# A change to a kernel

A Trainium2 kernel in raw Bass. Each change is traced through the code before it is run; then its result is given, and at the end why.

## The inputs

From the reference program:

~~~python
D_MODEL = 1024
BATCH = 1
SEQ = 1024
DEPTH = 2
DEC_BATCH = 8
DEC_SEQ = 16
PAST_LEN = 1024
CHUNK = 64
EPS = 1e-6
N_EVEN = (DEPTH + 1) // 2
N_ODD = DEPTH // 2
A_HEADS = 4
A_EXPAND = 128
A_HEAD_DIM = D_MODEL // 8
A_KEY_WIDTH = A_HEADS * A_EXPAND
A_WIDTH = A_HEADS * A_HEAD_DIM
POOL_WINDOWS = (2, 4, 8, 16)
B_GROUPS = len(POOL_WINDOWS)
B_GROUP_DIM = D_MODEL // 8
B_WIDTH = B_GROUPS * B_GROUP_DIM
POOL_HIST = max(POOL_WINDOWS) - 1
AB_IN = 2 * A_KEY_WIDTH + 2 * A_WIDTH + B_WIDTH
AB_OUT = A_WIDTH + B_WIDTH
C_BLOCK = 128
C_GROUPS = 8
C_WIDTH = 2 * D_MODEL
C_GROUP_DIM = C_WIDTH // C_GROUPS
D_FF = 2816
CONV_W = 3
kernel_name = "hgrn2_pool_cmlp_streaming_step"
_drawn_inputs = setup_inputs
def setup_inputs(seed: int = 0) -> dict:
    key = jax.random.key(seed)
    ks = jax.random.split(key, 24)
    f32 = jnp.float32
    def nrm(k, shape, scale):
        return scale * jax.random.normal(k, shape, f32)
    def gain(k, shape):
        return 1.0 + 0.05 * jax.random.normal(k, shape, f32)
    return {
        "x_prompt": nrm(ks[0], (BATCH, SEQ, D_MODEL), 1.0),
        "x_sample": nrm(ks[1], (DEC_BATCH, DEC_SEQ, D_MODEL), 1.0),
        "state_hgrn": nrm(ks[2], (N_EVEN, DEC_BATCH, A_HEADS, A_EXPAND, A_HEAD_DIM), 0.3),
        "state_pool": nrm(ks[3], (N_EVEN, DEC_BATCH, POOL_HIST, B_WIDTH), 1.0),
        "state_ffn_conv": nrm(ks[4], (DEPTH, DEC_BATCH, CONV_W - 1, D_FF), 1.0),
        "norm_mix": gain(ks[5], (DEPTH, D_MODEL)),
        "norm_ffn": gain(ks[6], (DEPTH, D_MODEL)),
        "norm_final": gain(ks[7], (D_MODEL,)),
        "hgrn_lb_logits": nrm(ks[8], (N_EVEN, A_KEY_WIDTH), 0.5),
        "w_in_ab": nrm(ks[9], (N_EVEN, D_MODEL, AB_IN), D_MODEL ** -0.5),
        "hgrn_out_gain": gain(ks[10], (N_EVEN, A_HEAD_DIM)),
        "pool_w": nrm(ks[11], (N_EVEN, B_GROUPS, B_GROUP_DIM, B_GROUP_DIM), B_GROUP_DIM ** -0.5),
        "pool_scale": gain(ks[12], (N_EVEN, B_WIDTH)),
        "w_out_ab": nrm(ks[13], (N_EVEN, AB_OUT, D_MODEL), AB_OUT ** -0.5),
        "w_uv_c": nrm(ks[14], (N_ODD, D_MODEL, 2 * C_WIDTH), D_MODEL ** -0.5),
        "c_ln_gain": gain(ks[15], (N_ODD, C_WIDTH)),
        "c_ln_bias": nrm(ks[16], (N_ODD, C_WIDTH), 0.02),
        "c_ws": nrm(ks[17], (N_ODD, C_GROUPS, C_BLOCK, C_BLOCK), C_BLOCK ** -0.5),
        "c_bs": gain(ks[18], (N_ODD, C_GROUPS, C_BLOCK)),
        "w_out_c": nrm(ks[19], (N_ODD, C_WIDTH, D_MODEL), C_WIDTH ** -0.5),
        "w_in_ffn": nrm(ks[20], (DEPTH, D_MODEL, 2 * D_FF), D_MODEL ** -0.5),
        "ffn_conv_w": nrm(ks[21], (DEPTH, CONV_W, D_FF), CONV_W ** -0.5),
        "ffn_conv_b": nrm(ks[22], (DEPTH, D_FF), 0.02),
        "w_out_ffn": nrm(ks[23], (DEPTH, D_FF, D_MODEL), D_FF ** -0.5),
    }
def setup_inputs(seed=0):
    import zlib
    import numpy as np
    out = dict(_drawn_inputs(seed))
    spreads = {}
    factors = {'state_hgrn': 5.352, 'c_ln_bias': 2.901, 'c_bs': 2.726, 'ffn_conv_b': 4.415}
    for name, (base, spread) in spreads.items():
        noise = np.random.default_rng([zlib.crc32(name.encode()), seed]).standard_normal(out[name].shape)
        drawn = base * np.exp(spread * noise) if base else spread * noise
        out[name] = __import__('jax').numpy.asarray(drawn.astype(out[name].dtype))
    for name, factor in factors.items():
        out[name] = (out[name] * factor).astype(out[name].dtype)
    return out
~~~

## The kernel

This version passes the check below. Parts that the changes do not touch are left out, as marked.

~~~python
from contextlib import ExitStack
import concourse.bass as bass
from concourse import mybir
from concourse.alu_op_type import AluOpType as ALU
F32 = mybir.dt.float32
F32R = mybir.dt.float32r
U8 = mybir.dt.uint8
ACT = mybir.ActivationFunctionType
ds = bass.ds
P = 128
D = 1024
SEQ = 1024
NS, SL = 8, 16
TOK = SEQ + NS * SL
TB = 384
NTB = TOK // TB
NT = TOK // P
KD = D // P
HEADS = 4
POOLW = (2, 4, 8, 16)
HIST = 15
# ... lines 22 to 27 left out
BANKS = 6
LN_ACT = 4
RAWS = 4
V_MIX, V_FFN, V_OUTG, V_PSC, V_LNG, V_LNB, NVEC = 0, 16, 32, 33, 37, 53, 69
class Plan:
    def __init__(self):
        self.piece, self.group, self.tick, self.at = 0, 0, 0, {}
    def add(self, name, pieces, groups, ticks):
        self.at[name] = (self.piece, self.group, self.tick)
# ... lines 37 to 50 left out
HT = TOK // 2
# ... lines 52 to 56 left out
RING = 3
RINGD = 4
M0 = 512 - CH
def build(nc, A, O):
    ctx = ExitStack()
    with ctx:
        def sem(name):
            return ctx.enter_context(nc.semaphore(name))
# ... lines 65 to 85 left out
        acc_free = sem("acc_free")
# ... lines 87 to 123 left out
        logf_ready = sem("logf_ready")
        k_ready = sem("k_ready")
        reset_ready = sem("reset_ready")
        decay_ready = sem("decay_ready")
        diff_ready = sem("diff_ready")
# ... lines 129 to 142 stand in the diff
        eqd_ready = sem("eqd_ready")
        ebl_ready = sem("ebl_ready")
# ... lines 145 to 154 left out
        osq_ready = sem("osq_ready")
# ... lines 156 to 212 left out
        E0 = CV0 + 384
# ... lines 214 to 216 left out
        def at(name, shape, dt, off):
            size = 1
            for s in shape[1:]:
                size *= s
            size *= 1 if dt == U8 else 4
            assert off + size <= EEND, (name, off + size, EEND)
            used[name] = (off, off + size)
            return nc.alloc_sbuf_tensor_at(name, shape, dt, offset=off)
        def slot(k):
            return W0 + k * SLOT
        xh = at("xh", [P, KD, TOK], F32R, XH0)
        xl = at("xl", [P, KD, TOK], F32R, XL0)
        work = at("work", [P, 24, TOK], F32, W0)
# ... lines 230 to 233 left out
        rstd = at("rstd", [P, TOK], F32, RS0)
        ident = at("ident", [P, P], F32, ID0)
        ones = at("ones", [P, P], F32, ON0)
        vec = at("vec", [P, NVEC + 3], F32, CV0)
# ... lines 238 to 250 left out
        ediff = at("ediff", [P, 2, HEADS, P], F32, o); o += 4096
        qsc = at("qsc", [P, 2, HEADS, 64], F32, o); o += 2048
        ksc = at("ksc", [P, 2, HEADS, P], F32, o); o += 4096
        sct = at("sct", [P, HEADS, P], F32, o); o += 2048
        vtok = at("vtok", [P, HEADS, P], F32, o); o += 2048
        ekd = at("ekd", [P, HEADS, P], F32, o); o += 2048
        kdt = at("kdt", [P, HEADS, P], F32, o); o += 2048
        stt = at("stt", [P, HEADS, P], F32, o); o += 2048
        masks = at("masks", [P, 7, 64], U8, o); o += 448
        ebl = at("ebl", [P, HEADS, NS], F32, o); o += 128
        smask = at("smask", [P, NS], F32, o); o += 32
        ebp = at("ebp", [P, 2, HEADS, 1], F32, o); o += 32
# ... lines 263 to 281 stand in the diff
        cv = at("cv", [P, 2, TOK], F32, o); o += 2 * SLOT
        gate = at("gate", [P, 2, TOK], F32, o); o += 2 * SLOT
# ... lines 284 to 369 left out
        ps = [psp[b // 2][:, b % 2 * 512:b % 2 * 512 + 512] for b in range(8)]
# ... lines 371 to 373 left out
        def tbs(tb):
            return slice(tb * TB, (tb + 1) * TB)
# ... lines 376 to 383 left out
        TAIL_D = {0: 5, 1: 0}
# ... lines 385 to 422 left out
        SUMMED_W, SUMMED_Y = (2, 1, 5, 6, 7), (1, 3, 6, 4, 7)
# ... lines 424 to 503 left out
        def pads_of(c):
            pad = (apad_a, apad_b)[c]
            return pad[:, 0:2 + SEQ], pad[:, 2 + SEQ:APW].rearrange("p (q s) -> p q s", q=NS)
        UNITS = (4, 5, 6, 7, 0, 1, 2, 3, 8, 9, 10, 11, 19, 18, 17, 16, 12, 13, 14, 15)
        TILES = (NT - 1,) + tuple(range(NT - 1))
# ... lines 509 to 532 stand in the diff
            return (3 + 3 * (j - BESIDE) + tb) % 4
        MIX_AFTER = tuple((1, 2)[k % 2] for k in range(8)) + (1, 1, 1, 1, 0, 0, 0, 0)
        MIX_FROM = tuple(sum(MIX_AFTER[:k]) for k in range(16))
        def mixed_at(u, k):
            first = MIX_FROM[8 * u + k]
            return range(first, first + MIX_AFTER[8 * u + k])
# ... lines 539 to 816 left out
        def _(pe):
# ... lines 818 to 987 left out
            def beside(j, after):
                for h in range(2):
                    pe.wait_ge(w_high_ready, 2 * j + h + 1)
                    pe.wait_ge(w_low_ready, 2 * j + h + 1)
                    for k in range(4):
                        kk = 4 * h + k
                        for c, (w, r) in enumerate(((wh, xh), (wh, xl), (wl, xh))):
                            first, last = kk == 0 and c == 0, kk == KD - 1 and c == 2
                            for tb in range(NTB):
                                if first:
                                    e = 3 * (j - BESIDE) + tb
                                    pe.wait_ge(acc_free, g0 + ((22, 25, 26, 27)[e] if e < 4 else 24 + e))
# ... lines 1000 to 1006 left out
            def turn_values(p, heads=range(HEADS)):
                for h in heads:
# ... lines 1009 to 1033 stand in the diff
            def outputs(p):
                pe.wait_ge(level_in, FIRST[p + 1])
                pe.wait_ge(eqd_ready, p + 1)
                pe.wait_ge(kdt_ready, p + 1)
                pe.wait_ge(v_ready, past(p))
                pe.wait_ge(state_ready, p)
                for h in range(HEADS):
                    out = ps[4][:, h * P:(h + 1) * P]
                    pe.matmul(out, vtok[:, h, :], sct[:, h, :], start=True, stop=False)
                    mm = pe.matmul(out, stt[:, h, :], eqd(p)[:, h, :], start=False, stop=True)
                mm.then_inc(o_mm, 1)
            def sample_outputs(r):
                pe.wait_ge(level_in, FIRST[1])
                pe.wait_ge(eqd_ready, 1)
                pe.wait_ge(v_ready, r + 1)
                pe.wait_ge(sin_loaded, 16 * HEADS)
                for h in PARTS[r]:
                    out = ps[5][:, h * P:(h + 1) * P]
                    pe.matmul(out, vtok[:, h, :], sct[:, h, :], start=True, stop=False)
                    for q in range(NS):
                        own = slice(q * SL, (q + 1) * SL)
                        mm = pe.matmul(out[:, own], sin_[:, h, q * P:(q + 1) * P], eqd(0)[:, h, own],
                                       start=False, stop=q == NS - 1)
                mm.then_inc(o_mm, 1)
# ... lines 1058 to 1065 left out
            def tail_rows_of(n):
                pe.wait_ge(acc_free, g0 + 3 * (BESIDE + 3 + n) + 3)
# ... lines 1068 to 1071 left out
            def pooled_product(n, tb, bank):
                gi = POOL_ORDER[n]
                pe.wait_ge(pooled_ready, n + 1)
                pe.matmul(ps[bank][:, 0:TB], poolw[:, gi, :], work[:, 16 + gi, tbs(tb)], start=True, stop=True)\
                    .then_inc(pool_mm, 1)
# ... lines 1077 to 1089 stand in the diff
                if kk in (2, 4, 5):
                    level((0, 2, 4, 5).index(kk))
                if kk == 6:
                    turn_keys(0)
            def after_two_heads(kk):
                if kk == 0:
                    pe.wait_ge(acc_free, g0 + 30)
# ... lines 1097 to 1212 left out
            def abo_half(u, n, h, after=None):
                rh, rl = ((oh, ol), (ph, pl))[h]
                pe.wait_ge(w_high_ready, n + 1)
                pe.wait_ge(w_low_ready, n + 1)
                for k in range(4):
                    if u == 0 and h == 0 and k == 0:
                        pe.wait_ge(oh_last, 1)
# ... lines 1220 to 1226 stand in the diff
                    if h == 1 and k == 3:
                        mm.then_inc(pe_tick, 1)
# ... lines 1229 to 1233 left out
            pe.wait_ge(acc_free, g0)
# ... lines 1235 to 1241 left out
            def abo_unit(n, g, sn, sg):
                for h, (rh, rl) in enumerate(((oh, ol), (ph, pl))):
                    pe.wait_ge(w_high_ready, n + h + 1)
                    pe.wait_ge(w_low_ready, n + h + 1)
                    for k in range(4):
                        for c, (w, r) in enumerate(((wh, rh), (wh, rl), (wl, rh))):
                            first, last = h == k == c == 0, h == 1 and k == 3 and c == 2
                            for tb in range(NTB):
# ... lines 1250 to 1256 stand in the diff
                            mm.then_inc(pe_tick, 1)
            for u in range(2, 5):
                abo_unit(n0 + 2 * u, g0 + 3 * u, n0 + 2 * u, g0 + 3 * u)
            def abo_group(d, tb):
                e = 15 + 3 * tb + d - 5
                acc_bank(g0 + e, g0 + e)
                for h, (rh, rl) in enumerate(((oh, ol), (ph, pl))):
                    pe.wait_ge(w_high_ready, n0 + 2 * d + h + 1)
                    pe.wait_ge(w_low_ready, n0 + 2 * d + h + 1)
                    hi, lo = tail_place(0, 2 * (d - 5) + h)
                    for k in range(4):
                        if tb == 2 and d == 5 and h == 0 and k == 3:
# ... lines 1269 to 1275 stand in the diff
                pe.wait_ge(conv_step[l], 9 * FJ)
                pe.wait_ge(d_out, 28 * l + 20)
# ... lines 1278 to 1504 left out
        def _(dve):
            def low(n, s):
                dve.wait_ge(w_high_ready, n + 1)
                dve.tensor_tensor(wl[:, s % 2, :], raw[:, s % RAWS, :], wh[:, s % 2, :].bitcast(F32), ALU.subtract)\
                    .then_inc(w_low_ready, 1)
            def v_low(n):
                c, k = divmod(n - V_N, 8)
                (high, low), place = v_place(c, k)
                dve.wait_ge(w_high_ready, n + 1)
# ... lines 1514 to 1522 stand in the diff
                dve.tensor_tensor(xs[:, d, tbs(tb)], ps[sg % BANKS][:, 0:TB], xs[:, d, tbs(tb)], ALU.add)\
                    .then_inc(acc_free, 1)
            def x_part(g):
                tb, d = divmod(g, KD)
                dve.wait_ge(xh_ready, g + 1)
                dve.tensor_tensor(xl[:, d, tbs(tb)], ps[TURN[g]][:, 0:TB], xh[:, d, tbs(tb)].bitcast(F32),
                                  ALU.subtract).then_inc(xl_ready, 1)
# ... lines 1530 to 1556 left out
            place_rstd(2)
# ... lines 1558 to 1564 stand in the diff
            low(4, 4)
            first_blocks(1, 0, 2)
            first_blocks(1, 1, 4)
# ... lines 1568 to 1614 stand in the diff
                if m >= 2:
                    dve.wait_ge(level_mm, m - 1)
                dve.tensor_tensor(blocks(qsc[:, m % 2], b), blocks(work[:, 0:4, cols(p)], 2 * b)[:, :, :, b:],
                                  blocks(ediff[:, m % 2], 2 * b)[:, :, :, b:], ALU.mult).then_inc(q_scaled, 1)
            def take_diagonal(p):
                dve.wait_ge(diag_mm, p + 1)
                if p:
                    dve.wait_ge(o_mm, past(p - 1))
                dve.tensor_tensor(sct[:, :, :], ps[5][:, :].rearrange("p (h c) -> p h c", h=HEADS),
                                  ident[:, :].rearrange("p (o c) -> p o c", o=1).to_broadcast([P, HEADS, P]),
                                  ALU.mult).then_inc(diag_in, 1)
            def take(m):
                p, b = LEVELS[m]
                dve.wait_ge(level_mm, m + 1)
# ... lines 1629 to 1631 left out
                last = P - b
                mask = masks[0:last, MOFF[b]:MOFF[b] + 1, :].rearrange("p o (n b) -> p o n b", b=b)
                dve.copy_predicated(blocks(sct[0:last, :, :], 2 * b)[:, :, :, b:],
                                    mask.to_broadcast([last, HEADS, 64 // b, b]),
# ... lines 1636 to 1643 stand in the diff
                dve.tensor_tensor(eqd(p), eqd(p), work[:, 0:4, cols(p)], ALU.mult).then_inc(eqd_ready, 1)
            def next_state(p):
# ... lines 1646 to 1648 left out
                for h in range(HEADS):
                    ins = dve.scalar_tensor_tensor(stt[:, h, :], stt[:, h, :], ebp[:, p % 2, h, :],
                                                   ps[5][:, h * P:(h + 1) * P], ALU.mult, ALU.add)
                ins.then_inc(state_ready, 1)
# ... lines 1653 to 1661 stand in the diff
                                  smask[:, 4 * c:4 * c + 4].rearrange("p (q o) -> p q o", o=1).to_broadcast([P, 4, P]),
                                  ALU.mult).then_inc(vm_ready, 1)
# ... lines 1664 to 1670 left out
            def stepped(ins):
                ins.then_inc(window_step, 1)
                steps[0] += 1
            def window(n, k):
# ... lines 1675 to 1677 left out
                dst = sums[k % 2]
                src, sdst = (sums[(k - 1) % 2], ssum[:, :]) if k else (None, ssum[:, :])
# ... lines 1680 to 1699 left out
                lo = 2 * w - 1
                stepped(dve.tensor_tensor(sdst[:, lo:PADS], ssrc[:, lo:PADS], ssrc[:, lo - w:PADS - w], ALU.add))
            def pooled(n):
                gi = POOL_ORDER[n]
                w = POOLW[gi]
                src = sums[gi % 2]
                ssrc = spad[:, gi, :] if gi % 2 else ssum[:, :]
                dve.wait_ge(window_step, steps[0])
                dve.scalar_tensor_tensor(src[:, 16:15 + w], src[:, 16:15 + w], float(w), cinv[:, 0:w - 1],
                                         ALU.mult, ALU.mult).then_inc(edge_fixed, 1)
# ... lines 1710 to 1713 left out
                dve.scalar_tensor_tensor(own, ssrc.rearrange("p (q s) -> p q s", q=NS)[:, :, HIST:],
                                         1.0 / w, own, ALU.mult, ALU.subtract).then_inc(pooled_ready, 1)
            def pool_low(r):
                y, hi, lo = pool_part(r)
                dve.wait_ge(ph_ready, r + 1)
                dve.tensor_tensor(lo, y, hi.bitcast(F32), ALU.subtract).then_inc(pl_ready, 1)
# ... lines 1720 to 1726 stand in the diff
                dve.wait_ge(q_act, 2 + h + 1)
                for s in SIDES:
                    ins = dve.tensor_tensor(work[:, h, s], work[:, h, s], work[:, 12 + h, s], ALU.mult)
                ins.then_inc(o_fin, 1)
            def head_low(h):
                dve.wait_ge(oh_ready, 2 * h + 2)
# ... lines 1733 to 1739 stand in the diff
            diff(1)
# ... lines 1741 to 2464 left out
        def _(act):
# ... lines 2466 to 2514 left out
            n0, g0, t0 = PLAN.at["ab"]
# ... lines 2516 to 2542 left out
            act.activation(vec[:, V_FFN:NVEC], ps[3][:, TB + V_FFN:TB + NVEC], ACT.Copy).then_inc(vec_ready, 1)
            for tb in range(NTB):
                act.wait_ge(norm_mm, tb + 1)
                act.activation(rstd[:, tbs(tb)], ps[6 + tb % 2][:, 0:TB], ACT.Copy).then_inc(rms_ready, 1)
            high(4, 4, t0 + 5)
            high(5, 5, t0 + 6)
            def q_silu_step(c):
                q = work[:, 2 * c:2 * c + 2, :]
                act.wait_ge(acc_free, g0 + 24)
# ... lines 2552 to 2558 stand in the diff
                elif k < 4:
                    act.wait_ge(act_prep, 2 + c)
                    act.activation(f, f, ACT.Exp, scale=-1.0).then_inc(act_prep, 1)
# ... lines 2562 to 2571 stand in the diff
                    logf_step(0)
                if j == 4:
                    logf_step(1)
# ... lines 2575 to 2582 stand in the diff
                high(2 * j + 3, 2 * j + 3, t0 + 4 * j + 4)
                if j == 4:
# ... lines 2585 to 2599 stand in the diff
                act.activation(vtok[:, hs, :], ps[4][:, :].rearrange("p (h c) -> p h c", h=HEADS)[:, hs, :], ACT.Copy)\
                    .then_inc(v_ready, 1)
            def sample_outputs(r):
                act.wait_ge(o_mm, r + 1)
                hs = slice(PARTS[r][0], PARTS[r][-1] + 1)
                act.activation(work[:, hs, SEQ:TOK], ps[5][:, :].rearrange("p (h c) -> p h c", h=HEADS)[:, hs, :],
                               ACT.Copy, scale=float(P) ** -0.5).then_inc(o_out, 1)
# ... lines 2607 to 2622 left out
            def query_decay(p):
                if p:
# ... lines 2625 to 2631 stand in the diff
                    act.activation(ekd[:, :, :], ekd[:, :, :], ACT.Exp).then_inc(kd_exp, 1)
# ... lines 2633 to 2649 stand in the diff
                act.activation(work[:, 0:4, cols(p)], ps[4][:, :].rearrange("p (h c) -> p h c", h=HEADS),
                               ACT.Copy, scale=float(P) ** -0.5).then_inc(o_out, 1)
            def head_square(i):
                p = NORMS[i]
# ... lines 2654 to 2662 stand in the diff
                act.wait_ge(onorm_out, i + 1)
                act.activation(s, s, ACT.Exp, scale=-0.5).then_inc(oinv, 1)
            def spare(p, kk):
                if kk == 1:
                    head_root(p - 2 if p < 7 else p - 1, 5)
                if p <= 5 and kk == 2:
                    n = p - 2
                    act.wait_ge(prow_mm, n + 1)
                    for r in range(2):
                        ins = act.activation(prow[r][:, POOL_ORDER[n], :], ps[4][:, r * P:(r + 1) * P], ACT.Copy)
# ... lines 2673 to 2681 left out
                if 4 <= p <= 7 and kk >= 3:
# ... lines 2683 to 2685 left out
                    act.activation(work[:, 16 + gi, tbs(tb)], ps[(5, 4, 5)[tb]][:, 0:TB], ACT.Identity,
                                   scale=vec[:, V_PSC + gi:V_PSC + gi + 1]).then_inc(yb_ready, 1)
# ... lines 2688 to 2723 left out
            for r in range(2):
                j = BESIDE + 1 + r
                high(2 * j + 1, 2 * j + 1, t0 + 4 * j)
                sample_values(r)
                sample_outputs(r)
                high(2 * j + 2, 2 * j + 2, t0 + 4 * j + 1)
            for p in range(1, NT):
                j = BESIDE + 2 + p
                for q in range(1, 8):
                    m = FIRST[p] + q - 1
                    if p >= 2 and q == 2:
                        outputs(p - 1)
                    if m + 2 < len(LEVELS):
                        exponents(m + 2)
                    if q == 1:
                        high(2 * j + 1, 2 * j + 1, t0 + 4 * j)
                    if p == 1:
                        if q == 1:
                            sample_values(2)
                        if q == 2:
                            sample_outputs(2)
                        if q == 4:
                            query_decay(1)
                        if q == 5:
                            key_decay(1)
                            last_decay(1)
                            values(1)
                            high(2 * j + 2, 2 * j + 2, t0 + 4 * j + 1)
# ... lines 2752 to 2778 left out
            n0, _, t0 = PLAN.at["abo"]
# ... lines 2780 to 2794 left out
            n0, g0, t0 = PLAN.at["abo"]
# ... lines 2796 to 3162 left out
        def _(pool):
# ... lines 3164 to 3168 left out
            def scale_weights(s, i, per, gain):
                n = per * i + s
                before = FFN_LOADS if s >= V_N else 0
                pool.wait_ge(raw_loaded[s % RAWS], 16 * (before + s // RAWS + 1) + (16 * (per // RAWS)) * i)
                if gain is None:
                    pool.wait_ge(w_scaled, n)
                    pool.sem_inc(w_scaled, 1)
                    return
                r = raw[:, s % RAWS, :].rearrange("p (k c) -> p k c", k=4)
                c = gain + 4 * (s % 2)
                g = vec[:, c:c + 4].rearrange("p (k o) -> p k o", o=1).to_broadcast([P, 4, P])
                pool.tensor_tensor(r, r, g, ALU.mult).then_inc(w_scaled, 1)
# ... lines 3181 to 3205 left out
            linked(pool.affine_select(out=smask[:, :], in_=smask[:, :], compare_op=ALU.is_ge, fill=0.0, base=0,
                                      pattern=[[-SL, NS]], channel_multiplier=1))
            pool.affine_select(out=smask[:, :], in_=smask[:, :], compare_op=ALU.is_ge, fill=0.0, base=SL - 1,
                               pattern=[[SL, NS]], channel_multiplier=-1).then_inc(setup_done, 1)
            for p in range(4, 6):
                scale_weights(p, 0, 4, V_MIX)
# ... lines 3212 to 3248 stand in the diff
            decay_samples(1)
            scale_weights(2 * BESIDE + 5, 0, 4, V_MIX)
            scale_weights(2 * BESIDE + 6, 0, 4, V_MIX)
            decay_samples(2)
            scale_weights(2 * BESIDE + 7, 0, 4, V_MIX)
# ... lines 3254 to 3267 stand in the diff
            linked(pool.memset(ssq_e[:, :], 0.0))
            def restore(d):
# ... lines 3270 to 3298 left out
            gain = V_MIX + KD
# ... lines 3300 to 3357 left out
def kernel(**inputs):
# ... lines 3359 to 3362 left out
    arrays, ins, outs = {}, {}, {}
# ... lines 3364 to 3366 left out
        ins[name] = nc.dram_tensor(f"in_{name}", a.shape, mybir.dt.from_np(a.dtype), kind="ExternalInput").ap()
    for name, shape in _OUTS:
        outs[name] = nc.dram_tensor(f"out_{name}", shape, F32, kind="ExternalOutput").ap()
# ... lines 3370 to 3372 left out
~~~

## The check

Each version is built for the chip and then run in the instruction-level simulator with its race detector on. The run must end, and the outputs must be finite and agree with the reference within bounds. A version can fail by a data race, a semaphore race, a deadlock, NaN or inf, wrong values, a read of memory that it has not written, or a refusal by the build. The simulator fills memory that was never written with NaN and refuses most reads of bytes that still belong to an earlier tile. The race detector takes semaphore waits and drains, with what follows from them, as order. Queue order serves between TensorE's matmuls and transposes, except in the row-tile case below; on another engine it does not order a compute instruction's write after an earlier compute instruction's read, whatever the distance. It also counts as data races, when nothing orders them, two engines on one PSUM bank and 32-partition quadrant, reads included; two matmuls from different row tiles of one tiling mode into one bank and quadrant; and two Pool instructions in which different Q7 cores both read or both write the same 16 partitions, the cores being counted from each operand's start partition. A wait on an engine's compute instruction covers its earlier compute instructions. Most reads of SBUF or PSUM bytes last written under another tensor's name are refused, padding included.

## Change 1, to the kernel above

~~~diff
--- before.py
+++ after.py
@@ -129,14 +129,12 @@
         eq_ready = sem("eq_ready")
         ek_ready = sem("ek_ready")
         q_scaled = sem("q_scaled")
-        k_scaled = sem("k_scaled")
         level_mm = sem("level_mm")
         level_in = sem("level_in")
         diag_mm = sem("diag_mm")
         diag_in = sem("diag_in")
         kd_diff = sem("kd_diff")
         kd_exp = sem("kd_exp")
-        kd_scaled = sem("kd_scaled")
         kd_mm = sem("kd_mm")
         kdt_ready = sem("kdt_ready")
         eqd_exp = sem("eqd_exp")
@@ -263,19 +261,22 @@
         cinv = at("cinv", [P, 16], F32, o); o += 64
         PADS = NS * (HIST + SL)
         ssum = at("ssum", [P, PADS], F32, o); o += 4 * PADS
-        resetm = at("resetm", [P, TOK], F32, E0)
+        resetm = at("resetm", [P, SEQ + HEADS * P], F32, E0)
         maskf = at("maskf", [P, 7, 64], F32, E0 + 8192)
         sin_ = at("sin_", [P, HEADS, TOK], F32, slot(12))
-        vmb = (stt[:, :, :], work[:, 4:8, SEQ:TOK])
-        hstage = work[0:NS * HIST, 4:8, SEQ:TOK]
-        poolw = work[:, 20:24, SEQ:TOK]
-        prow = (work[:, 8:12, 0:P], work[:, 20:24, 0:P])
+        kb = at("kb", [P, 5, NT, HEADS, P], F32, slot(4))
+        kt, bt = kb[:, 0], kb[:, 4]
+        vmb = (stt[:, :, :], kt[:, NT - 1])
+        hstage = kt[0:NS * HIST, NT - 1]
+        poolw = bt[:, NT - 1]
+        prow = (work[:, 8:12, 0:P], bt[:, 0])
         spad = at("spad", [P, HEADS, PADS], F32, slot(13))
         sums = [at(f"sums{b}", [P, 16 + SEQ], F32, slot(14 + b)) for b in range(2)]
         POOL_ORDER = (3, 2, 1, 0)
         oh = at("oh", [P, HEADS, TOK], F32R, slot(8))
         ol = at("ol", [P, HEADS, TOK], F32R, slot(12))
-        ph = at("ph", [P, HEADS, TOK], F32R, slot(20))
+        pht = at("pht", [P, NT, HEADS, P], F32R, slot(20))
+        ph = pht[:, :, :, :].rearrange("p t h c -> p h t c")
         pl = at("pl", [P, HEADS, TOK], F32R, slot(16))
         APW = 2 + SEQ + NS * (2 + SL)
         o = slot(0)
@@ -509,24 +510,33 @@
         BESIDE = 9
         PARTS = ((0, 1), (2,), (3,))
         NORMS = (1, 2, 3, 4, 5, 0, 6, 7, 8)
-        HALF = {True: (64, 32, 16, 8, 4, 2, 1), False: (8, 4, 2, 1)}
+        HALF = {True: (1, 64, 32, 16, 8, 4, 2), False: (1, 8, 4, 2)}
         MOFF = {64: 0, 32: 1, 16: 2, 8: 3, 4: 4, 2: 5, 1: 6}
         LEVELS = tuple((p, b) for p in range(NT) for b in HALF[p > 0])
         FIRST = tuple(sum(len(HALF[r > 0]) for r in range(p)) for p in range(NT + 1))
         def cols(p):
             return slice(TILES[p] * P, (TILES[p] + 1) * P)
-        def keys_scaled(m):
-            return m + 1 - sum(b == 1 for _, b in LEVELS[:m + 1])
+        def exponents_of(p, b):
+            lower = kt[:, TILES[p]]
+            row = [list(lower.ap[0]), [2 * b, HEADS * P // (2 * b)], [16 * TOK + b, 2], [1, b]]
+            return bass.AP(lower.tensor, lower.offset, row)
         def blocks(ap, b):
             return ap.rearrange("p h (n b) -> p h n b", b=b)
         def eqd(p):
-            return work[:, 8:12, SEQ:TOK] if p else work[:, 20:24, SEQ:TOK]
+            return work[:, 8:12, SEQ:TOK] if p else bt[:, NT - 1]
         SIDES = (slice(0, SEQ - P), slice(SEQ, TOK))
         LASTS = slice(SEQ - P, SEQ)
         def pool_part(r):
             g, c = ((slice(1, 4), tbs(0)), (slice(1, 4), tbs(1)), (slice(0, 1), slice(0, 2 * TB)),
                     (slice(0, 4), tbs(2)))[r]
-            return work[:, 16:20, :][:, g, c], ph[:, g, c], pl[:, g, c]
+            y, lo = (t[:, g, c].rearrange("p g (t c) -> p g t c", c=P) for t in (work[:, 16:20, :], pl))
+            return y, ph[:, g, c.start // P:c.stop // P, :], lo
+        def scanned(t, r):
+            return t[:, 2 * r:min(2 * r + 2, NT)].rearrange("p t h c -> p (t h c)")
+        def pair(t, c):
+            return t[:, :, 2 * c:2 * c + 2, :].rearrange("p t h c -> p t (h c)")
+        def tokens(r, k, tb):
+            return r[:, k, 3 * tb:3 * tb + 3, :] if r is ph else r[:, k, tbs(tb)]
         def past(p):
             return p + len(PARTS)
         def beside_bank(j, tb):
@@ -1009,25 +1019,25 @@
                     mm = pe.transpose(ps[4][:, h * P:(h + 1) * P], work[:, 8 + h, cols(p)], ident[:, :])
                 mm.then_inc(v_mm, 1)
             def turn_keys(p):
-                pe.wait_ge(kd_scaled, p + 1)
+                pe.wait_ge(kd_exp, p + 1)
                 for h in range(HEADS):
                     mm = pe.transpose(ps[4][:, h * P:(h + 1) * P], ekd[:, h, :], ident[:, :])
                 mm.then_inc(kd_mm, 1)
             def diagonal(p):
+                pe.wait_ge(ek_ready, FIRST[p] + 1)
                 for h in range(HEADS):
-                    mm = pe.matmul(ps[5][:, h * P:(h + 1) * P], work[:, 4 + h, cols(p)], work[:, h, cols(p)],
+                    mm = pe.matmul(ps[5][:, h * P:(h + 1) * P], ksc[:, FIRST[p] % 2, h, :], work[:, h, cols(p)],
                                    start=True, stop=True)
                 mm.then_inc(diag_mm, 1)
             def level(m):
                 p, b = LEVELS[m]
                 last = P - b
                 pe.wait_ge(q_scaled, m + 1)
-                if b > 1:
-                    pe.wait_ge(k_scaled, keys_scaled(m))
+                pe.wait_ge(ek_ready, m + 1)
                 if m >= 2:
                     pe.wait_ge(level_in, m - 1)
                 for h in range(HEADS):
-                    key = ksc[:, m % 2, h, 0:last] if b > 1 else work[:, 4 + h, cols(p)][:, 0:last]
+                    key = ksc[:, m % 2, h, 0:last]
                     mm = pe.matmul(ps[6 + m % 2][0:last, h * 64:(h + 1) * 64], key, qsc[:, m % 2, h, :],
                                    start=True, stop=True)
                 mm.then_inc(level_mm, 1)
@@ -1077,13 +1087,12 @@
             def head_sums(i, bank):
                 pe.wait_ge(osq_ready, i + 1)
                 for h in range(HEADS):
-                    mm = pe.matmul(ps[bank][:, h * P:(h + 1) * P], ones[:, :], work[:, 4 + h, cols(NORMS[i])],
+                    mm = pe.matmul(ps[bank][:, h * P:(h + 1) * P], ones[:, :], kt[:, TILES[NORMS[i]], h, :],
                                    start=True, stop=True)
                 mm.then_inc(onorm_mm, 1)
             def after_samples(kk):
                 if kk == 0:
                     pe.wait_ge(acc_free, g0 + 24)
-                    pe.wait_ge(k_ready, 2)
                     pe.wait_ge(q_act, 2)
                     diagonal(0)
                     level(0)
@@ -1220,7 +1229,7 @@
                         pe.wait_ge(ol_ready, HEADS + 1)
                     for c, (w, r) in enumerate(((wh, rh), (wh, rl), (wl, rh))):
                         for tb in range(NTB):
-                            mm = pe.matmul(ps[3 * u + tb][:, 0:TB], w[:, n % 2, k * P:(k + 1) * P], r[:, k, tbs(tb)],
+                            mm = pe.matmul(ps[3 * u + tb][:, 0:TB], w[:, n % 2, k * P:(k + 1) * P], tokens(r, k, tb),
                                            start=h == 1 and k == 0 and c == 0, stop=h == 0 and k == 3 and c == 2)
                             if h == 0 and k == 3 and c == 2:
                                 mm.then_inc(pe_tick, 1)
@@ -1250,7 +1259,7 @@
                                 if first:
                                     acc_bank(g + tb, sg + tb)
                                 mm = pe.matmul(ps[(sg + tb) % BANKS][:, 0:TB], w[:, (sn + h) % 2, k * P:(k + 1) * P],
-                                               r[:, k, tbs(tb)], start=first, stop=last)
+                                               tokens(r, k, tb), start=first, stop=last)
                                 if last:
                                     mm.then_inc(pe_tick, 1)
                         if h == 0 and k == 3:
@@ -1269,7 +1278,7 @@
                             norm_block(0, 1, ssq_e)
                         for c, (w, r) in enumerate(((hi, rh), (hi, rl), (lo, rh))):
                             mm = pe.matmul(ps[(g0 + e) % BANKS][:, 0:TB], w[:, k * P:(k + 1) * P],
-                                           r[:, k, tbs(tb)], start=h == k == c == 0, stop=h == 1 and k == 3 and c == 2)
+                                           tokens(r, k, tb), start=h == k == c == 0, stop=h == 1 and k == 3 and c == 2)
                 mm.then_inc(pe_tick, 1)
             by_token_block(0, abo_group, ssq_e)
             def turn_tails(l):
@@ -1514,9 +1523,14 @@
                 dve.scalar_tensor_tensor(low[:, place, :], raw[:, n % RAWS, :], vec[:, V_MIX + KD + k:V_MIX + KD + k + 1],
                                          high[:, place, :].bitcast(F32), ALU.mult, ALU.subtract).then_inc(w_low_ready, 1)
             def scaled(dst, bank, tb, tick):
+                src, scale = ps[bank % BANKS][:, 0:TB], rstd[:, tbs(tb)]
+                if len(dst.shape) == 3:
+                    src, scale = (t.rearrange("p (t c) -> p t c", c=P) for t in (src, scale))
                 dve.wait_ge(pe_tick, tick)
-                dve.tensor_tensor(dst, ps[bank % BANKS][:, 0:TB], rstd[:, tbs(tb)], ALU.mult)\
-                    .then_inc(acc_free, 1)
+                dve.tensor_tensor(dst, src, scale, ALU.mult).then_inc(acc_free, 1)
+            def unit_out(j, tb):
+                u = UNITS[j]
+                return kt[:, 3 * tb:3 * tb + 3, u - 4, :] if 4 <= u < 8 else work[:, u, tbs(tb)]
             def add_down(d, tb, g, sg, tick):
                 dve.wait_ge(pe_tick, tick)
                 dve.wait_ge(acc_free, g - 12)
@@ -1558,7 +1572,7 @@
             n0, g0, t0 = PLAN.at["ab"]
             def first_blocks(j, tb, tick):
                 dve.wait_ge(rms_ready, tb + 1)
-                scaled(work[:, UNITS[j], tbs(tb)], 3 * j + tb, tb, tick)
+                scaled(unit_out(j, tb), 3 * j + tb, tb, tick)
             first_blocks(0, 0, 1)
             first_blocks(0, 1, 3)
             first_blocks(0, 2, 6)
@@ -1568,47 +1582,56 @@
             low(5, 5)
             first_blocks(1, 2, 8)
             def logf(c):
-                z, f = work[:, 4 + 2 * c:6 + 2 * c, :], work[:, 20 + 2 * c:22 + 2 * c, :]
+                z, f = pair(kt, c), pair(bt, c)
                 dve.wait_ge(act_prep, 5 + c)
                 dve.scalar_tensor_tensor(f, z, 0.0, f, ALU.min, ALU.subtract).then_inc(logf_ready, 1)
-            def log_keys(c):
-                z, f = work[:, 4 + 2 * c:6 + 2 * c, :], work[:, 20 + 2 * c:22 + 2 * c, :]
-                dve.wait_ge(logf_ready, c + 1)
-                dve.tensor_tensor(z, f, z, ALU.subtract).then_inc(logf_ready, 1)
-            def decay(h):
-                dve.wait_ge(logf_ready, 3 + h // 2)
+            def decay(r):
+                dve.wait_ge(logf_ready, 2)
                 dve.wait_ge(reset_ready, 3)
-                dve.tensor_tensor_scan(work[:, 20 + h, :], resetm[:, :], work[:, 20 + h, :], 0.0,
-                                       ALU.mult, ALU.add).then_inc(decay_ready, 1)
+                f, reset = scanned(bt, r), resetm[:, 0:SEQ] if r < 4 else resetm[:, SEQ:SEQ + HEADS * P]
+                dve.tensor_tensor_scan(f, reset, f, 0.0, ALU.mult, ALU.add).then_inc(decay_ready, 1)
+            def key_exponents(r):
+                dve.wait_ge(decay_ready, r + 1)
+                c = P if r < 4 else SL
+                z, b = (scanned(t, r).rearrange("p (n c) -> p n c", c=c) for t in (kt, bt))
+                dve.tensor_tensor(z[:, :, 1:], z[:, :, 1:], b[:, :, 0:c - 1], ALU.add).then_inc(k_ready, 1)
             for j in range(2, BESIDE):
                 if j > 2:
                     low(2 * j + 1, 2 * j + 1)
                 if j == 6:
                     logf(1)
-                    log_keys(0)
-                if j == 7:
-                    log_keys(1)
+                if j in (7, 8):
+                    decay(2 * j - 14)
+                    if j > 7:
+                        key_exponents(2 * j - 15)
+                low(2 * j + 2, 2 * j + 2)
+                for tb in range(NTB):
+                    scaled(unit_out(j, tb), g0 + 3 * j + tb, tb, t0 + 4 * j + 2 + tb)
+                if j == 5:
+                    logf(0)
                 if j in (7, 8):
                     decay(2 * j - 13)
-                low(2 * j + 2, 2 * j + 2)
-                for tb in range(NTB):
-                    scaled(work[:, UNITS[j], tbs(tb)], g0 + 3 * j + tb, tb, t0 + 4 * j + 2 + tb)
-                if j == 5:
-                    logf(0)
-                if j in (6, 7):
-                    decay(2 * j - 12)
+                    key_exponents(2 * j - 14)
             def evict(j):
                 for tb in range(NTB):
-                    scaled(work[:, UNITS[j], tbs(tb)], beside_bank(j, tb), tb, t0 + 4 * j + 2 + tb)
+                    scaled(unit_out(j, tb), beside_bank(j, tb), tb, t0 + 4 * j + 2 + tb)
             def diff(m):
                 p, b = LEVELS[m]
                 if m >= 2:
-                    dve.wait_ge(k_scaled, keys_scaled(m - 2))
+                    dve.wait_ge(ek_ready, m - 1)
                     dve.wait_ge(q_scaled, m - 1)
-                bv, ev = blocks(work[:, 20:24, cols(p)], 2 * b), blocks(ediff[:, m % 2], 2 * b)
-                first = 0 if b > 1 else 1
-                mid = bv[:, :, :, b - 1:b].to_broadcast([P, HEADS, P // (2 * b), 2 * b - first])
-                dve.tensor_tensor(ev[:, :, :, first:], bv[:, :, :, first:], mid, ALU.subtract).then_inc(diff_ready, 1)
+                bv, ev = (t.rearrange("p h (n b) -> p (h n) b", b=2 * b) for t in (bt[:, TILES[p]], ediff[:, m % 2]))
+                if b == 1:
+                    if m >= 2:
+                        dve.wait_ge(level_mm, m - 1)
+                    dve.tensor_tensor(ksc[:, m % 2], kt[:, TILES[p]], bt[:, TILES[p]], ALU.subtract)
+                    dve.tensor_tensor(ev[:, :, 1:], bv[:, :, 1:], bv[:, :, 0:1], ALU.subtract)\
+                        .then_inc(diff_ready, 1)
+                    return
+                mid = bv[:, :, b - 1:b].rearrange("p n (o u) -> p n o u", o=1)\
+                    .to_broadcast([P, HEADS * P // (2 * b), 2, b])
+                dve.tensor_tensor(ev.rearrange("p n (u b) -> p n u b", b=b), exponents_of(p, b), mid, ALU.subtract)\
+                    .then_inc(diff_ready, 1)
             def scale_queries(m):
                 p, b = LEVELS[m]
                 dve.wait_ge(eq_ready, m + 1)
@@ -1636,8 +1659,8 @@
                                     blocks(ps[6 + m % 2][0:last, 0:256].rearrange("p (h c) -> p h c", h=HEADS), b))\
                     .then_inc(level_in, 1)
             def sample_key_diff():
-                bv, ev = blocks(work[:, 20:24, cols(0)], SL), blocks(ekd[:, :, :], SL)
-                dve.tensor_tensor(ev, bv[:, :, :, SL - 1:SL].to_broadcast([P, HEADS, NS, SL]), bv, ALU.subtract)\
+                bv, kv, ev = (blocks(t, SL) for t in (bt[:, NT - 1], kt[:, NT - 1], ekd[:, :, :]))
+                dve.tensor_tensor(ev, bv[:, :, :, SL - 1:SL].to_broadcast([P, HEADS, NS, SL]), kv, ALU.subtract)\
                     .then_inc(kd_diff, 1)
             def decayed_queries(p):
                 dve.wait_ge(eqd_exp, p + 1)
@@ -1653,9 +1676,6 @@
             def sample_values(j):
                 h, c = divmod(j, 2)
                 dve.wait_ge(v_ready, (1, 1, 2, 3)[h])
-                if j == 1:
-                    dve.wait_ge(k_scaled, keys_scaled(FIRST[1] - 1))
-                    dve.wait_ge(kd_scaled, 1)
                 if j >= 2:
                     dve.wait_ge(ssd_mm, j - 1)
                 dve.tensor_tensor(vmb[j % 2], vtok[:, h:h + 1, :].to_broadcast([P, 4, P]),
@@ -1720,7 +1740,7 @@
             def head_norm(i):
                 o = work[:, 0:4, cols(NORMS[i])]
                 dve.wait_ge(oinv, i + 1)
-                dve.scalar_tensor_tensor(o, o, vec[:, V_OUTG:V_OUTG + 1], work[:, 4:8, cols(NORMS[i])],
+                dve.scalar_tensor_tensor(o, o, vec[:, V_OUTG:V_OUTG + 1], kt[:, TILES[NORMS[i]]],
                                          ALU.mult, ALU.mult).then_inc(o_normed, 1)
             def head_gate(h):
                 dve.wait_ge(o_normed, NT - 1)
@@ -1733,7 +1753,10 @@
                 for s in SIDES:
                     ins = dve.tensor_tensor(ol[:, h, s], work[:, h, s], oh[:, h, s].bitcast(F32), ALU.subtract)
                 ins.then_inc(ol_ready, 1)
-            dve.wait_ge(decay_ready, HEADS)
+            decay(4)
+            key_exponents(3)
+            key_exponents(4)
+            dve.wait_ge(k_ready, 5)
             dve.wait_ge(q_act, 2)
             dve.wait_ge(setup_done, 3)
             diff(0)
@@ -2552,7 +2575,7 @@
                 act.activation(q, q, ACT.Silu).then_inc(q_act, 1)
             def logf_step(k):
                 c = k % 2
-                z, f = work[:, 4 + 2 * c:6 + 2 * c, :], work[:, 20 + 2 * c:22 + 2 * c, :]
+                z, f = pair(kt, c), pair(bt, c)
                 if k < 2:
                     act.wait_ge(acc_free, g0 + 6 * (c + 1))
                     act.activation(f, z, ACT.Abs).then_inc(act_prep, 1)
@@ -2562,10 +2585,6 @@
                 else:
                     act.wait_ge(act_prep, 4 + c)
                     act.activation(f, f, ACT.Ln, bias=1.0).then_inc(act_prep, 1)
-            def key_step(c):
-                z = work[:, 4 + 2 * c:6 + 2 * c, :]
-                act.wait_ge(logf_ready, 3 + c)
-                act.activation(z, z, ACT.Exp).then_inc(k_ready, 1)
             for j in range(2, BESIDE):
                 high(2 * j + 2, 2 * j + 2, t0 + 4 * j + 1)
                 if j == 2:
@@ -2575,8 +2594,6 @@
                     logf_step(2)
                 if j == 5:
                     logf_step(4)
-                if j == 7:
-                    key_step(0)
                 if j == 8:
                     q_silu_step(0)
                     q_silu_step(1)
@@ -2585,15 +2602,20 @@
                     logf_step(3)
                 if j == 5:
                     logf_step(5)
-                if j == 7:
-                    key_step(1)
             def exponents(m):
                 p, b = LEVELS[m]
                 ev = blocks(ediff[:, m % 2], 2 * b)
                 act.wait_ge(diff_ready, m + 1)
                 act.activation(ev[:, :, :, b:], ev[:, :, :, b:], ACT.Exp).then_inc(eq_ready, 1)
-                if b > 1:
-                    act.activation(ev[:, :, :, 0:b], ev[:, :, :, 0:b], ACT.Exp, scale=-1.0).then_inc(ek_ready, 1)
+                if b == 1:
+                    act.activation(ksc[:, m % 2], ksc[:, m % 2], ACT.Exp, scale=-1.0).then_inc(ek_ready, 1)
+                    return
+                if m >= 2:
+                    act.wait_ge(level_mm, m - 1)
+                    if LEVELS[m - 2][1] == 1:
+                        act.wait_ge(diag_mm, LEVELS[m - 2][0] + 1)
+                act.activation(blocks(ksc[:, m % 2], 2 * b)[:, :, :, 0:b], ev[:, :, :, 0:b], ACT.Exp, scale=-1.0)\
+                    .then_inc(ek_ready, 1)
             def sample_values(r):
                 act.wait_ge(v_mm, r + 1)
                 hs = slice(PARTS[r][0], PARTS[r][-1] + 1)
@@ -2625,7 +2647,7 @@
                     act.wait_ge(o_mm, past(p - 1))
                 else:
                     act.wait_ge(ebl_ready, 1)
-                act.activation(eqd(p), work[:, 20:24, cols(p)], ACT.Exp).then_inc(eqd_exp, 1)
+                act.activation(eqd(p), bt[:, TILES[p]], ACT.Exp).then_inc(eqd_exp, 1)
             def key_decay(p):
                 if p == 0:
                     act.wait_ge(kd_diff, 1)
@@ -2633,17 +2655,17 @@
                     return
                 act.wait_ge(kd_mm, p)
                 for h in range(HEADS):
-                    b = work[:, 20 + h, cols(p)]
-                    ins = act.activation(ekd[:, h, :], b, ACT.Exp, bias=b[:, P - 1:P], scale=-1.0)
+                    ins = act.activation(ekd[:, h, :], kt[:, TILES[p], h, :], ACT.Exp,
+                                         bias=bt[:, TILES[p], h, P - 1:P], scale=-1.0)
                 ins.then_inc(kd_exp, 1)
             def last_decay(p):
                 if p:
                     if p >= 3:
                         act.wait_ge(state_ready, p - 1)
-                    last = blocks(work[:, 20:24, cols(p)], P)[:, :, :, P - 1]
+                    last = blocks(bt[:, TILES[p]], P)[:, :, :, P - 1]
                     act.activation(ebp[:, p % 2, :, 0], last, ACT.Exp).then_inc(ebl_ready, 1)
                 else:
-                    last = blocks(work[:, 20:24, cols(p)], SL)[:, :, :, SL - 1]
+                    last = blocks(bt[:, TILES[p]], SL)[:, :, :, SL - 1]
                     act.activation(ebl[:, :, :], last, ACT.Exp).then_inc(ebl_ready, 1)
             def outputs(p):
                 act.wait_ge(o_mm, past(p))
@@ -2654,9 +2676,9 @@
                 act.wait_ge(o_out, past(p))
                 if p == 0:
                     act.wait_ge(hist_mm, 1)
-                act.activation(work[:, 4:8, cols(p)], work[:, 0:4, cols(p)], ACT.Square).then_inc(osq_ready, 1)
+                act.activation(kt[:, TILES[p]], work[:, 0:4, cols(p)], ACT.Square).then_inc(osq_ready, 1)
             def head_root(i, bank):
-                s = work[:, 4:8, cols(NORMS[i])]
+                s = kt[:, TILES[NORMS[i]]]
                 act.wait_ge(onorm_mm, i + 1)
                 act.activation(s, ps[bank][:, :].rearrange("p (h c) -> p h c", h=HEADS), ACT.Ln, bias=eps_c,
                                scale=1.0 / P).then_inc(onorm_out, 1)
@@ -3212,37 +3234,19 @@
             linked(pool.memset(resetm[:, :], 1.0))
             pool.memset(resetm[:, 0:SEQ].rearrange("p (t c) -> p t c", c=P)[:, :, 0:1], 0.0)\
                 .then_inc(reset_ready, 1)
-            pool.memset(resetm[:, SEQ:TOK].rearrange("p (t c) -> p t c", c=SL)[:, :, 0:1], 0.0)\
+            pool.memset(resetm[:, SEQ:].rearrange("p (t c) -> p t c", c=SL)[:, :, 0:1], 0.0)\
                 .then_inc(reset_ready, 1)
             pool.memset(ksc[:, :], 0.0).then_inc(reset_ready, 1)
             for j in range(3, BESIDE + 1):
                 for s in (2 * j, 2 * j + 1):
                     scale_weights(s, 0, 4, V_MIX)
-            def scale_keys(m):
-                p, b = LEVELS[m]
-                if b == 1:
-                    return
-                pool.wait_ge(ek_ready, keys_scaled(m))
-                if m >= 2:
-                    pool.wait_ge(level_mm, m - 1)
-                pool.tensor_tensor(blocks(ksc[:, m % 2], 2 * b)[:, :, :, 0:b],
-                                   blocks(work[:, 4:8, cols(p)], 2 * b)[:, :, :, 0:b],
-                                   blocks(ediff[:, m % 2], 2 * b)[:, :, :, 0:b], ALU.mult).then_inc(k_scaled, 1)
-            def decayed_keys(p):
-                pool.wait_ge(kd_exp, p + 1)
-                pool.tensor_tensor(ekd[:, :, :], ekd[:, :, :], work[:, 4:8, cols(p)], ALU.mult).then_inc(kd_scaled, 1)
             def decay_samples(h):
                 pool.wait_ge(o_mm, (1, 1, 2, 3)[h])
                 pool.wait_ge(ebl_ready, 1)
                 sv = sin_[:, h, 0:SEQ].rearrange("p (q v) -> p q v", q=NS)
                 pool.tensor_tensor(sv, sv, ebl[:, h, :].rearrange("p (q o) -> p q o", o=1).to_broadcast([P, NS, P]),
                                    ALU.mult).then_inc(sstate_decayed, 1)
-            pool.wait_ge(k_ready, 2)
-            for m in range(4):
-                scale_keys(m)
-                if m == 1:
-                    scale_weights(2 * BESIDE + 2, 0, 4, V_MIX)
-            decayed_keys(0)
+            scale_weights(2 * BESIDE + 2, 0, 4, V_MIX)
             scale_weights(2 * BESIDE + 3, 0, 4, V_MIX)
             decay_samples(0)
             scale_weights(2 * BESIDE + 4, 0, 4, V_MIX)
@@ -3254,14 +3258,10 @@
             for p in range(1, NT):
                 j = BESIDE + 2 + p
                 gain = V_MIX if p < 8 else None
-                for q in range(1, 8):
-                    scale_keys(FIRST[p] + q - 1)
-                    if q == 6:
-                        decayed_keys(p)
-                    if q in (3, 6):
-                        scale_weights(2 * j + (2 if q == 3 else 3), 0, 4, gain)
-                    if p == 1 and q == 2:
-                        decay_samples(3)
+                if p == 1:
+                    decay_samples(3)
+                for s in (2, 3):
+                    scale_weights(2 * j + s, 0, 4, gain)
             scale_weights(42, 0, 4, None)
             scale_weights(43, 0, 4, None)
             pool.wait_ge(level_mm, len(LEVELS))
~~~

### Trace

1. Hunks in diff order.
- Semaphores `k_scaled` and `kd_scaled` go.
- `resetm` becomes 1536 wide. `kb` at `slot(4)` gives `kt` and `bt`. `vmb`, `hstage`, `poolw`, `prow` move onto them. `ph` is a view of tile-major `pht`.
- `HALF` puts b=1 first. New helpers are `exponents_of`, `scanned`, `pair`, `tokens`. `eqd(0)` and `pool_part` change.
- PE: `turn_keys` waits `kd_exp`, `diagonal` and `level` wait `ek_ready` and read `ksc`. `head_sums` reads `kt`. Output matmuls use `tokens`.
- DVE: `scaled` and `unit_out`, `logf`, five `decay` scans, `key_exponents`, a new `diff`. `sample_values(1)` loses two waits.
- ACT: `key_step` goes. `exponents` writes `ksc`. The decay functions read `kt` and `bt`.
- Pool: `scale_keys` and `decayed_keys` go.

2. Layout. One plane of `kb` is 9*4*128*4 = 18432 bytes, four slots of 4608. `kt` is slots 4 to 7, and plane 4 is slots 20 to 23. The total is 20 slots, ending at slot 24 as `work` does. `pht` at `slot(20)` has the same tile-major form as `bt`, so each token block overwrites the same tokens as before. `prow[1]` is tile 0 of `bt`, and `poolw` is tile 8.

3. Names. Could a read find bytes written as `work`? z is written through `unit_out` into `kb`, f by `act.activation(f, z, ACT.Abs)` into `kb`. `head_square` writes `kt`, and `head_sums`, `head_root` and `head_norm` use `kt`. Units 0 to 3 and 8 upward stay in `work`. The printed readers agree.

4. Arithmetic. `logf` gives f = min(z,0) - ln(1+exp(-|z|)), and the old key was exp(f-z). `key_exponents` forms E_t = z_t + b_(t-1), keeping z at a segment start. Then exp(mid-E_t) = exp(f_t-z_t)*exp(mid-b_t), the old scaled key. At b=1, `kt` minus `bt` with `scale=-1.0` gives exp(f-z). `key_decay` gives exp(b_last-E_t), the old product. Since mid includes f_t, the exponent is at most zero for the used lower halves, so nothing overflows.

5. Scans. For r=0..3 `scanned(bt, r)` is two tiles, 1024 elements, with a reset every 128. r=4 has 512 elements against `resetm[:, SEQ:SEQ+512]` with 32 resets 16 apart, matching four heads of 128 sample tokens. j=7 runs decay 0, decay 1, exponents 0. j=8 runs decay 2, exponents 1, decay 3, exponents 2. Afterwards come decay 4, exponents 3 and 4. `dve.wait_ge(decay_ready, r + 1)` reaches 5, and `dve.wait_ge(k_ready, 5)` stands before `diff(0)`.

6. `resetm` grows from 4608 to 6144 bytes, under `maskf` at 8192. The start of `ediff` is not printed. If `ediff` and `qsc` begin at `E0`, they end at exactly 6144. Does `diff(0)` then write after an unordered scan read? `key_exponents(4)` waits `decay_ready` 5 first, which covers every scan.

7. `exponents_of`: partition step kept, then [2b, 512/2b], [18432+b, 2], [1, b]. The plane distance is 4*4608 = 18432 elements, equal to `16*TOK`, so half 0 is the lower half of `kt` and half 1 the upper half of `bt`. At b=64 the step is 18496, below the 32768 that the Trainium skill's page on SBUF reports as failing in the 16-bit field. Partitions come only from dim 0, as that page demands, and the step stays inside the `kb` row. `mid` and the output are [P, n, 2, b], three free dims.

8. `ksc` reuse. m=0 (b=1) fills `ksc[0]` after `reset_ready` 3. m=2 on ACT waits `level_mm` 1 and `diag_mm` 1, so level 0 and diagonal 0 have read it. m=4 is b=1 for p=1: DVE waits `level_mm` 3 before overwriting `ksc[0]`. m=5 waits `level_mm` 4. m=6 waits `level_mm` 5 and `diag_mm` 2. The last level, 59, waits 58. Upper columns hold finite older keys or the memset zeros, and `copy_predicated` masks them. At b=1 element 0 of `ediff` is unwritten, but only `ev[:, :, :, b:]` is read.

9. `ediff` reuse: `diff(m)` waits `ek_ready` m-1 and `q_scaled` m-1, covering both readers of level m-2. The b=1 branch increments on its second instruction, which covers the subtract into `ksc`.

10. `sample_values(1)` writes `kt` tile 8 with waits on Pool gone. The Pool readers are gone too; remaining readers are DVE's four sample diffs and `sample_key_diff`. `diagonal(0)` now reads `ksc`. `v_ready` 1 comes from an ACT copy; if that copy follows ACT's waits on `diff_ready` 4 and `kd_diff` 1, it carries the order. PE's `turn_keys(0)` waits `kd_exp` 1, itself after `kd_diff`. The lines placing these calls are left out, though the printed `for r in range(2)` loop comes after the block where they must stand.

11. `head_square` on tile p: ACT waits its own `o_out`, `past(p)`, which covers `key_decay(p)`. DVE's diffs are covered by ACT's earlier `diff_ready` waits.

12. `pool_part`: y, hi and lo are [P,3,3,128], [P,1,6,128] or [P,4,3,128], equal shapes. `tokens(ph, k, tb)` is [P,3,128] against a 384-column output: 384 elements each, in the same order. The Trainium skill does not say whether a builder wants equal dimension lists. `r is ph` holds, since the tuples carry that object.

13. Deadlock. ACT now waits for PE at `exponents(m + 2)`: at p, q=1 this needs `level(FIRST[p])` and `diagonal(p)`. `high(2 * j + 1, ...)` follows on ACT, and PE needs it only at h=1. Level F belongs to the first half of the block, so that weight is not circular there. ACT's `outputs(p - 1)` and `head_root(..., 5)` also come after that exponent. Does PE place `diagonal(p)` behind something that needs them? PE lines 1097 to 1212 are left out, so no cycle is shown. DVE's `level_mm` wait in `diff(4)` needs level 2, hence take 0; that order is also left out.

14. Pool's weights now run without key waits, but each still waits `raw_loaded`. `decay_samples(3)` waits `o_mm` 3, which needs weights up to 25 at most, all scaled earlier. Weights 26 and 27 serve the next block.

15. No printed line fails. The riskiest new access is the `ksc` overwrite after the diagonal, closed by `act.wait_ge(diag_mm, LEVELS[m - 2][0] + 1)`. What remains open is a wait cycle between ACT and the unseen placement of `diagonal(p)`. A pass is expected.

Verdict before the run: it passes the check (chance of passing: 66 in 100).

### Result

The version deadlocked.

~~~text
DeadlockException: Deadlock detected!
simulate(): machine quiescent with 6 timeline(s) still parked — deadlock:
  Core 0: PE waits for ACT, ACT waits for PE.
  The program has branches, so an instruction said to be still to come may never run.
  Core 0: PE is stuck at I-2515 (EventSemaphore, just before kernel.py:1062): v_ready (Sem195) is 2 and must be >= 3. ACT I-27598 (Activation, kernel.py:2622) would add 1, but comes 4 instructions after I-27592, where ACT is stuck; 8 more instructions would add to it.
  Core 0: ACT is stuck at I-27592 (EventSemaphore, just before kernel.py:2617): level_mm (Sem183) is 4 and must be >= 5. PE I-2531 (Matmult, kernel.py:1041) would add 1, but comes 14 instructions after I-2515, where PE is stuck; 55 more instructions would add to it.
  Core 0: PL is stuck at I-31284 (EventSemaphore, just before kernel.py:3247): o_mm (Sem196) is 2 and must be >= 3. PE I-2524 (Matmult, kernel.py:1065) would add 1, but comes 9 instructions after I-2515, where PE is stuck; 8 more instructions would add to it.
  Core 0: SP is stuck at I-249 (DMACopy, kernel.py:557): w_low_ready (Sem132) is 25 and must be >= 26. DVE I-20672 (TensorTensor, kernel.py:1517) would add 1, but DVE is stuck at it; 94 more instructions would add to it.
  Core 0: DVE is stuck at I-20672 (TensorTensor, kernel.py:1517): w_high_ready (Sem131) is 25 and must be >= 26. ACT I-27596 (Activation, kernel.py:2496) would add 1, but comes 3 instructions after I-27592, where ACT is stuck; 94 more instructions would add to it.
~~~

## Why change 1 failed

Another version passed the same check. Against the failing version:

~~~diff
--- before.py
+++ after.py
@@ -2602,11 +2602,13 @@
                     logf_step(3)
                 if j == 5:
                     logf_step(5)
-            def exponents(m):
+            def level_queries(m):
                 p, b = LEVELS[m]
-                ev = blocks(ediff[:, m % 2], 2 * b)
+                ev = blocks(ediff[:, m % 2], 2 * b)[:, :, :, b:]
                 act.wait_ge(diff_ready, m + 1)
-                act.activation(ev[:, :, :, b:], ev[:, :, :, b:], ACT.Exp).then_inc(eq_ready, 1)
+                act.activation(ev, ev, ACT.Exp).then_inc(eq_ready, 1)
+            def level_keys(m):
+                p, b = LEVELS[m]
                 if b == 1:
                     act.activation(ksc[:, m % 2], ksc[:, m % 2], ACT.Exp, scale=-1.0).then_inc(ek_ready, 1)
                     return
@@ -2614,8 +2616,11 @@
                     act.wait_ge(level_mm, m - 1)
                     if LEVELS[m - 2][1] == 1:
                         act.wait_ge(diag_mm, LEVELS[m - 2][0] + 1)
-                act.activation(blocks(ksc[:, m % 2], 2 * b)[:, :, :, 0:b], ev[:, :, :, 0:b], ACT.Exp, scale=-1.0)\
-                    .then_inc(ek_ready, 1)
+                act.activation(blocks(ksc[:, m % 2], 2 * b)[:, :, :, 0:b],
+                               blocks(ediff[:, m % 2], 2 * b)[:, :, :, 0:b], ACT.Exp, scale=-1.0).then_inc(ek_ready, 1)
+            def exponents(m):
+                level_queries(m)
+                level_keys(m)
             def sample_values(r):
                 act.wait_ge(v_mm, r + 1)
                 hs = slice(PARTS[r][0], PARTS[r][-1] + 1)
@@ -2753,17 +2758,20 @@
                 j = BESIDE + 2 + p
                 for q in range(1, 8):
                     m = FIRST[p] + q - 1
-                    if p >= 2 and q == 2:
-                        outputs(p - 1)
+                    if p == 1 and q == 2:
+                        sample_outputs(2)
+                        level_keys(m + 1)
                     if m + 2 < len(LEVELS):
-                        exponents(m + 2)
+                        level_queries(m + 2)
                     if q == 1:
                         high(2 * j + 1, 2 * j + 1, t0 + 4 * j)
+                        if p >= 2:
+                            outputs(p - 1)
+                    if m + 2 < len(LEVELS) and (p, q) != (1, 1):
+                        level_keys(m + 2)
                     if p == 1:
                         if q == 1:
                             sample_values(2)
-                        if q == 2:
-                            sample_outputs(2)
                         if q == 4:
                             query_decay(1)
                         if q == 5:
~~~

At p=1, q=1 ACT runs `exponents(m + 2)` with m=4, that is `exponents(6)`. Since `LEVELS[4]` is (1, 1), it waits `level_mm` 5 and then `diag_mm` 2. `sample_values(2)`, which raises `v_ready` to 3, comes later in the same trip. PE stands at `pe.wait_ge(v_ready, r + 1)` with r=2, and its level-4 matmul comes 14 instructions later. Each queue waits for the other. Pool (`o_mm` 3), DVE and SP are held behind them.

The rule, from the code and message: a queue stopped at a wait cannot reach its own later increment. Before the change `exponents(6)` waited only for `diff_ready`; the `level_mm` wait stood on Pool in `scale_keys`, so ACT went on to `sample_values(2)`.

In the repair, `(p, q) != (1, 1)` skips `level_keys(6)` there, and `level_keys(m + 1)` with m=5 runs it at q=2, after `sample_values(2)` and `sample_outputs(2)`. That cures the cycle; the reuse waits stay. Moving `outputs(p - 1)` and `high` ahead of `level_keys` for later tiles likely removes similar cycles.

A chip would hang too: the Trainium skill's page on debugging hangs names unsatisfiable semaphore waits as a cause.

The trace in hindsight. Step 13 went wrong. It asked whether PE places `diagonal(p)` behind something ACT does later, tried only `high`, `outputs(p - 1)` and `head_root`, and never ran p=1, where `sample_values(2)` follows. Step 8 had already computed that `exponents(6)` waits `level_mm` 5 and `diag_mm` 2.

Printed lines fix PE's order. `sample_outputs(2)` overwrites head 3 of `ps[5]`. `take_diagonal(1)` reads `ps[5]` only after `dve.wait_ge(o_mm, past(p - 1))`, which is 3 and includes `sample_outputs(2)`. So `diagonal(1)` must follow `sample_outputs(2)`, which needs `v_ready` 3, which ACT gives only after the `diag_mm` wait: a cycle.

Step 14 also passed `decay_samples(3)` on weights alone; its `o_mm` 3 needs the same `v_ready` 3. The value and layout steps recount correctly, such as 60 levels with the last waiting for 58.

To carry over. When a buffer-reuse wait moves from one engine to another with its work, list every increment the new engine issues after that wait and check, in the boundary trip of each loop, that the awaited instruction needs none of them. Order on an unseen queue can be inferred from who must read a shared bank before it is overwritten.
